# A change to a kernel

A Trainium2 kernel in Tile. Each change is traced through the code before it is run; then its result is given, and at the end why.

## The inputs

From the reference program:

~~~python
D_MODEL = 1024
BATCH = 1
SEQ = 1024
DEPTH = 1
CHUNK = 64
N_META = 16
Q_BLOCK = 128
D_CONV = 512
CONV_WIDTH = 31
N_HEADS = 8
QK_NOPE = 64
QK_ROPE = 32
V_HEAD = 64
D_ATTN = N_HEADS * V_HEAD
Q_LORA = 384
KV_LORA = 256
ROPE_THETA = 10000.0
D_MIX = D_CONV + D_ATTN
D_IN = 2 * D_CONV + Q_LORA + KV_LORA + QK_ROPE
D_FF = 2816
FFN_CONV_WIDTH = 3
EPS = 1e-6
NEG = -1e30
kernel_name = 'hymba_conformer_mla_convffn_block'
_first_inputs = setup_inputs
_narrow_inputs = setup_inputs
~~~

The reference program's inputs, by name, type and shape:

~~~text
x: float32 [1, 1024, 1024]
meta_tokens: float32 [16, 1024]
mix_norm_g: float32 [1, 1024]
w_in: float32 [1, 1024, 1696]
q_norm_g: float32 [1, 384]
w_uq: float32 [1, 384, 768]
kv_norm_g: float32 [1, 256]
w_ukv: float32 [1, 256, 1024]
conv_w: float32 [1, 31, 512]
conv_b: float32 [1, 512]
conv_ln_g: float32 [1, 512]
conv_ln_b: float32 [1, 512]
conv_out_g: float32 [1, 512]
attn_out_g: float32 [1, 512]
w_out: float32 [1, 1024, 1024]
ffn_norm_g: float32 [1, 1024]
w_ffn_up: float32 [1, 1024, 5632]
ffn_conv_w: float32 [1, 3, 5632]
ffn_conv_b: float32 [1, 5632]
w_ffn_down: float32 [1, 2816, 1024]
final_norm_g: float32 [1024]
~~~

## The kernel

This version passes the check below. Parts that the changes do not touch are left out, as marked.

~~~python
from contextlib import ExitStack
import numpy as np
import concourse.bass as bass
import concourse.tile as tile
from concourse import mybir
from concourse.masks import make_identity
from concourse._compat import with_exitstack
F32 = mybir.dt.float32
F32R = mybir.dt.float32r
I32 = mybir.dt.int32
AF = mybir.ActivationFunctionType
ALU = mybir.AluOpType
AX = mybir.AxisListType
PSUM = bass.MemoryType.PSUM
DRAM = bass.MemoryType.DRAM
P = 128
D = 1024
SEQ = 1024
NMETA = 16
T = NMETA + SEQ
TP = T + 16
Q0 = 14
NQ = T - Q0
CHUNK = 64
DC = 512
NTAP = 31
H = 8
DN = 64
DR = 32
DV = 64
QL = 384
KL = 256
FF = 2816
NFF = FF // P
EPS = 1e-6
NEG = -(2.0 ** 100)
SCALE = float((DN + DR) ** -0.5)
ROPE_THETA = 10000.0
NPAGES = 43
KT = [(0, 80)] + [(80 + 128 * i, 128) for i in range(7)] + [(976, 80)]
KG = [(0, 3), (3, 6), (6, 9)]
QT = [(16 + 128 * j, 128) for j in range(8)]
BLK = [(14, 336), (336, 720), (720, 1040)]
UNITS = [
    [(14, 336), (336, 720), (720, 1040)],
    [(80, 560), (560, 1040)],
    [(208, 620), (620, 1040)],
    [(336, 720), (720, 1040)],
    [(464, 720), (720, 1040)],
    [(592, 1040)],
    [(720, 1040)],
    [(848, 1040)],
    [(912, 1040)],
]
UCH = [(0, 342), (342, 684), (684, 1026)]
def mask_rows():
    pos = np.arange(TP)
    chunk = np.where(pos < NMETA, 0, 1 + (pos - NMETA) // CHUNK)
    real = pos < T
    qrows, krows = [], []
    for c in range(16):
        qrows.append(chunk == c)
        krows.append(chunk == c + 1)
    for qc, kc in (((3,), (4, 5)), ((9,), (10, 11)), ((14, 15), (16,))):
        qrows.append(np.isin(chunk, qc))
        krows.append(np.isin(chunk, kc))
    qm = np.where(np.array(qrows) & real, np.float32(NEG), np.float32(0)).astype(np.float32)
    km = (np.array(krows + [np.ones(TP, bool)]) & real).astype(np.float32)
    return qm, km
NMASK = 19
RM = DN + DR + NMASK
def rope_tables():
    inv_freq = (1.0 / (np.float32(ROPE_THETA) ** (np.arange(0, DR, 2, dtype=np.float32) / np.float32(DR)))).astype(np.float32)
    ang = np.arange(TP, dtype=np.float32)[:, None] * inv_freq[None, :]
    return np.cos(ang).astype(np.float32), np.sin(ang).astype(np.float32)
@with_exitstack
def block_kernel(ctx: ExitStack, tc: tile.TileContext, a: dict, out: bass.AP):
    nc = tc.nc
    V, S, G, PE, SY = nc.vector, nc.scalar, nc.gpsimd, nc.tensor, nc.sync
    cpool = ctx.enter_context(tc.tile_pool(name="consts", bufs=1))
    pages = ctx.enter_context(tc.tile_pool(name="pages", bufs=NPAGES))
    tiny = ctx.enter_context(tc.tile_pool(name="tiny", bufs=16))
    psum = ctx.enter_context(tc.tile_pool(name="psum", bufs=8, space=PSUM))
    dram = ctx.enter_context(tc.tile_pool(name="dram", bufs=1, space=DRAM))
    front = ExitStack()
    small = front.enter_context(tc.tile_pool(name="small", bufs=2))
    make = ExitStack()
    early = make.enter_context(tc.tile_pool(name="early", bufs=3))
    prob = []
    back = []
    cnt = [0]
    def nm(s):
        cnt[0] += 1
        return f"{s}_{cnt[0]}"
    def page(name, shape, dt=F32):
        return pages.tile(shape, dt, name=nm(name), tag="pg")
    def aux(name, shape, dt=F32):
        if not back:
            return page(name, shape, dt)
        return back[0].tile(shape, dt, name=nm(name), tag="aux")
    def halfpage(name, shape):
        return small.tile(shape, F32, name=nm(name), tag="half", bufs=1)
    def ea(name, tag, shape):
        return early.tile(shape, F32, name=nm(name), tag=tag)
    def pb(name, tag, shape, dt=F32):
        return prob[0].tile(shape, dt, name=nm(name), tag=tag, bufs=3 if tag == "p32" else 4)
    def ti(name, n=16):
        return tiny.tile([P, n], F32, name=nm(name), tag="ti")
    def bank(name):
        return psum.tile([P, 512], F32, name=nm(name), tag="b")
    def f(x):
        return x.bitcast(F32)
    ident = cpool.tile([P, P], F32, name="ident")
    make_identity(nc, ident)
    cosq = cpool.tile([P, 9, 16], F32, name="cosq")
    mixT = cpool.tile([P, 8], F32, name="mixT")
    sinq = cpool.tile([P, 9, 16], F32, name="sinq")
    krall = early.tile([P, 9, 2, 16], F32, name="krall", bufs=1)
    G.memset(krall, 0.0)
    latT = cpool.tile([P, 5], F32, name="latT")
    outT = cpool.tile([P, 8], F32, name="outT")
    convw = cpool.tile([P, 4, NTAP + 1], F32, name="convw")
    convc = cpool.tile([P, 4, 15], F32, name="convc")
    ffnw = cpool.tile([P, 2 * NFF, 4], F32, name="ffnw")
    def transpose(dst, src, n):
        PE.transpose(out=dst, in_=src, identity=ident[:n, :n])
    def mm3(ps, terms, first=True, last=True):
        n = len(terms)
        for i, (wh, wl, xh, xl) in enumerate(terms):
            PE.matmul(ps, lhsT=wh, rhs=xh, start=(first and i == 0), stop=False)
            PE.matmul(ps, lhsT=wh, rhs=xl, start=False, stop=False)
            PE.matmul(ps, lhsT=wl, rhs=xh, start=False, stop=(last and i == n - 1))
    def split_ps(hi, lo, ps):
        S.activation(hi, ps, AF.Copy)
        V.tensor_tensor(lo, ps, f(hi), ALU.subtract)
    epst = cpool.tile([P, 1], F32, name="epst")
    G.memset(epst, EPS)
    def rsqrt(r, ss, scale, w, n=P, eps=EPS, root=False, eng=V):
        v, t = ti("v", w)[:n], ti("t", w)[:n]
        if root:
            S.activation(t, ss, AF.Sqrt, scale=scale, bias=epst[:n])
            V.reciprocal(r, t)
        else:
            i = ti("i", w)[:n]
            V.tensor_scalar(v, ss, scale, eps, ALU.mult, ALU.add)
            V.tensor_scalar(i.bitcast(I32), v.bitcast(I32), 1, None, ALU.logical_shift_right)
            V.tensor_scalar(r.bitcast(I32), i.bitcast(I32), -1, 0x5F3759DF, ALU.mult, ALU.add)
        eng.tensor_scalar(v, ss, -0.5 * scale, -0.5 * eps, ALU.mult, ALU.add)
        for _ in range(1 if root else 3):
            if w == 1:
                V.scalar_tensor_tensor(t, r, r, v, ALU.mult, ALU.mult)
            else:
                eng.tensor_tensor(t, r, r, ALU.mult)
                eng.tensor_tensor(t, t, v, ALU.mult)
            if eng is V:
                V.scalar_tensor_tensor(r, t, 1.5, r, ALU.add, ALU.mult)
            else:
                eng.tensor_scalar(t, t, 1.5, None, ALU.add)
                eng.tensor_tensor(r, t, r, ALU.mult)
    w_in_k = a["w_in"].rearrange("(k p) c -> p k c", p=P)
    queue, ready = [], {}
    def want(key, src, shape):
        queue.append((key, src, shape))
    for m in range(4):
        want(("g", m), a["w_ag"][4 + m], [P, 8, P])
        want(("a", m), a["w_ag"][m], [P, 8, P])
    for k0 in (0, 3, 6):
        kk = min(3, 8 - k0)
        want(("kv", k0), w_in_k[:, k0:k0 + kk, 2 * DC + QL:], [P, kk, KL + DR])
    for k0 in (0, 2, 4, 6):
        want(("cq", k0), w_in_k[:, k0:k0 + 2, 2 * DC:2 * DC + QL], [P, 2, QL])
        want("uqr", a["w_uqr"].rearrange("(k p) c -> p k c", p=P), [P, 3, 256])
    uqn = a["w_uqn"].rearrange("(k p) c -> p k c", p=P)
    want(("uqn", 0), uqn[:, :, :256], [P, 3, 256])
    want("uk", a["w_uk"].rearrange("(k p) c -> p k c", p=P), [P, 2, 512])
    want(("uqn", 1), uqn[:, :, 256:], [P, 3, 256])
    want("uv", a["w_uv"].rearrange("(k p) c -> p k c", p=P), [P, 2, 512])
    for k in range(8):
        want(("out", k), a["w_out"][k * P:(k + 1) * P], [P, D])
    for i in range(NFF):
        want(("up", i), a["w_up"][i], [P, 8, P])
        want(("up", NFF + i), a["w_up"][NFF + i], [P, 8, P])
    for half in range(2):
        for k in range(NFF):
            want(("down", half, k), a["w_down"][k * P:(k + 1) * P], [P, D])
    at = {key: i for i, (key, _, _) in enumerate(queue)}
    loaded, issued, raws = [0], [0], {}
    def load(upto):
        while loaded[0] < min(upto, len(queue)):
            key, src, shape = queue[loaded[0]]
            loaded[0] += 1
            raws[key] = aux("raw", shape)
            SY.dma_start(out=raws[key], in_=src)
    def fetch(upto, eng=None):
        while issued[0] < min(upto, len(queue)):
            key, src, shape = queue[issued[0]]
            issued[0] += 1
            load(issued[0])
            raw = raws.pop(key)
            new = aux if key == ("up", 2 * NFF - 1) else page
            wh, wl = new("wh", shape, F32R), new("wl", shape, F32R)
            if key[0] == "out":
                V.tensor_scalar(raw, raw, outT[:, key[1]:key[1] + 1], None, ALU.mult)
            if eng is None:
                S.activation(wh, raw, AF.Copy)
            else:
                eng.tensor_copy(wh, raw)
            G.tensor_tensor(wl, raw, f(wh), ALU.subtract)
            ready[key] = (wh, wl)
    def weight(key, ahead=3):
        fetch(at[key] + 1 + ahead)
        return ready[key]
    def load_x(i):
        pos, n = KT[i]
        xt = page("xt", [P, D])
        if i == 0:
            SY.dma_start(out=xt[:NMETA], in_=a["meta_tokens"])
            SY.dma_start(out=xt[NMETA:80], in_=a["x"][0:64])
        elif i == 8:
            G.memset(xt[64:80], 0.0)
            SY.dma_start(out=xt[:64], in_=a["x"][960:1024])
        else:
            SY.dma_start(out=xt, in_=a["x"][pos - NMETA:pos - NMETA + n])
        return xt
    ACH = [(0, 336), (336, 720), (720, 1040)]
    accs = []
    def glu(m, c, u, ahead=3):
        gh, gl = weight(("g", m), ahead)
        ah, al = weight(("a", m), ahead)
        c0, c1 = ACH[c]
        w = c1 - c0
        pg_ = bank("pg")
        mm3(pg_[:, :w], [(gh[:, k], gl[:, k], nH[k][:, c0:c1], nL[k][:, c0:c1]) for k in range(8)])
        sg = ea("sg", "sg", [P, w])
        S.activation(sg, pg_[:, :w], AF.Sigmoid)
        pa = bank("pa")
        mm3(pa[:, :w], [(ah[:, k], al[:, k], nH[k][:, c0:c1], nL[k][:, c0:c1]) for k in range(8)])
        return V.tensor_tensor(u[:, 16 + c0:16 + c1], pa[:, :w], sg, ALU.mult).ins
    def glu_page():
        u = page("u", [P, TP])
        G.memset(u[:, :16], 0.0)
        return u
    def conv31(m, u):
        acc = page("acc", [P, NQ])
        accs.append(acc)
        n = NQ // 2
        even, odd = u[:, 0:TP:2], u[:, 1:TP:2]
        y0, y1 = acc[:, 0:NQ:2], acc[:, 1:NQ:2]
        d = halfpage("d", [P, TP // 2 - 1])
        V.tensor_scalar(y1, odd[:, 15:15 + n], convw[:, m, 30:31], convw[:, m, 31:32], ALU.mult, ALU.add)
        for k in range(15):
            V.scalar_tensor_tensor(y1, odd[:, k:k + n], convc[:, m, k:k + 1], y1, ALU.mult, ALU.add)
        V.tensor_tensor(d, even[:, 1:], odd[:, :TP // 2 - 1], ALU.subtract)
        V.tensor_tensor(even, even, odd, ALU.subtract)
        for k in range(16):
            V.scalar_tensor_tensor(y0, even[:, k:k + n], convw[:, m, 2 * k:2 * k + 1], y0 if k else y1, ALU.mult, ALU.add)
        for k in range(15):
            V.scalar_tensor_tensor(y1, d[:, k:k + n], convw[:, m, 2 * k + 1:2 * k + 2], y1, ALU.mult, ALU.add)
    nH, nL = [], []
    us = []
# ... lines 261 to 263 left out
    SY.dma_start(out=mixT, in_=a["mix_norm_gT"])
# ... lines 265 to 268 left out
    def stats_x(g):
        ss, xns = ti("ss", 3), []
        stats[g] = ss, xns
        if g == 2:
            G.memset(ss, 1.0)
        for j, i in enumerate(range(*KG[g])):
            n = KT[i][1]
            xn = page("xn", [P, D])
            xns.append(xn)
            S.activation(xn[:n], x_tiles[i][:n], AF.Square, accum_out=ss[:n, j:j + 1])
            yield
    stats = {}
    def norm_x(g):
        ss, xns = stats[g]
        r = ti("r", 3)
        rsqrt(r, ss, 1.0 / D, 3, root=(g == 1))
        for j, i in enumerate(range(*KG[g])):
            n = KT[i][1]
            V.tensor_scalar(xns[j][:n], x_tiles[i][:n], r[:n, j:j + 1], None, ALU.mult)
        return xns
    def norm_each(g):
        xns = []
        for i in range(*KG[g]):
            n = KT[i][1]
            xn, ss, r = page("xn", [P, D]), ti("ss", 1), ti("r", 1)
            S.activation(xn[:n], x_tiles[i][:n], AF.Square, accum_out=ss[:n])
            rsqrt(r[:n], ss[:n], 1.0 / D, 1, n, root=True)
            V.tensor_scalar(xn[:n], x_tiles[i][:n], r[:n], None, ALU.mult)
            xns.append(xn)
        return xns
# ... lines 299 to 321 left out
        for _ in stats_x(1):
# ... lines 323 to 326 left out
        for _ in range(2):
# ... lines 328 to 335 left out
    SY.dma_start(out=convw, in_=a["conv_wb"])
    SY.dma_start(out=cosq, in_=a["cos"].rearrange("(i p) c -> p i c", p=P))
    SY.dma_start(out=sinq, in_=a["sin"].rearrange("(i p) c -> p i c", p=P))
    SY.dma_start(out=latT, in_=a["lat_gT"])
    SY.dma_start(out=outT, in_=a["out_gT"])
    SY.dma_start(out=ffnw, in_=a["ffn_conv_wb"])
# ... lines 342 to 352 left out
    def glu3(c):
        if c == 0:
            us.append(glu_page())
        glu(3, c, us[-1])
        if c == 2:
            conv31(3, us[-1])
    def rope(dst, ps, i, n, g):
        ta = ea("ropea", "ta", [P, g, 2, 16])
        tb = ea("ropeb", "tb", [P, g, 2, 16])
        cb = cosq[:n, i, :].unsqueeze(1).unsqueeze(1).broadcast_to([n, g, 2, 16])
        sb = sinq[:n, i, :].unsqueeze(1).broadcast_to([n, g, 16])
        V.tensor_tensor(ta[:n], ps, cb, ALU.mult)
        V.tensor_tensor(tb[:n, :, 0, :], ps[:, :, 1, :], sb, ALU.mult)
        V.tensor_tensor(tb[:n, :, 1, :], ps[:, :, 0, :], sb, ALU.mult)
        G.tensor_tensor(dst[:, :, 0, :], ta[:n, :, 0, :], tb[:n, :, 0, :], ALU.subtract)
        G.tensor_tensor(dst[:, :, 1, :], ta[:n, :, 1, :], tb[:n, :, 1, :], ALU.add)
    class Latent:
        def __init__(self, name, width, step, extra):
            self.name, self.width, self.step, self.extra = name, width, step, extra
            self.tot = width + extra
            self.cH, self.cL = [], []
            self.work = {}
# ... lines 375 to 441 left out
    def rot_multiply(g, odd):
        rts = []
        wrh, wrl = weight("uqr", 4)
        for i in range(*KG[g]):
            pos, n = KT[i]
            ps = bank("pr")
            mm3(ps[:n, :256], [(cqH[k][:, pos:pos + n], cqL[k][:, pos:pos + n], wrh[:, k], wrl[:, k]) for k in range(3)])
            rt = ea("rt", "odd" if odd else "even", [P, 256])
            rope(rt[:n].rearrange("p (g x c) -> p g x c", g=H, x=2), ps[:n, :256].rearrange("p (g x c) -> p g x c", g=H, x=2), i, n, H)
            rts.append(rt)
        return rts
# ... lines 453 to 466 left out
    def rot(g, odd):
        rts[g] = rot_multiply(g, odd)
# ... lines 469 to 476 left out
    for i, step in enumerate(steps):
# ... lines 478 to 480 left out
    qmask_d = dram.tile([NMASK, TP], F32, name="qmask_d")
    kmask_d = dram.tile([NMASK + 1, TP], F32, name="kmask_d")
    SY.dma_start(out=qmask_d, in_=a["qmask"])
    SY.dma_start(out=kmask_d, in_=a["kmask"])
    qh_d = dram.tile([H, DN + DR, T], F32, name="qh_d")
    ql_d = dram.tile([H, DN + DR, T], F32, name="ql_d")
    kh_d = dram.tile([H, DN, TP], F32, name="kh_d")
    kl_d = dram.tile([H, DN, TP], F32, name="kl_d")
    krh_d = dram.tile([DR, TP], F32, name="krh_d")
    krl_d = dram.tile([DR, TP], F32, name="krl_d")
    SY.dma_start(out=krh_d, in_=f(kvH[2]))
    SY.dma_start(out=krl_d, in_=f(kvL[2]))
    mix_a_pages, mix_b_pages = {}, {}
    def mix_page(pages_, t, name):
        j = t // 2
        if j not in pages_:
            pages_[j] = page(name, [P, 2, DC] if t < 8 else [2, 1, DC])
        return pages_[j]
    def mixa(t):
        return mix_page(mix_a_pages, t, "mixa")[:P if t < 8 else 2, t % 2]
    def mixb(t):
        return mix_page(mix_b_pages, t, "mixb")[:P if t < 8 else 2, t % 2]
    first = []
# ... lines 504 to 517 left out
        SY.dma_start(out=f(kh)[DN:DN + DR], in_=krh_d)
        SY.dma_start(out=f(qh)[DN + DR:RM, Q0:T], in_=qmask_d[:, Q0:T])
        SY.dma_start(out=f(kh)[DN + DR:RM + 1], in_=kmask_d)
# ... lines 521 to 527 left out
        SY.dma_start(out=f(kl)[DN:], in_=krl_d)
        return qh, ql, kh, kl
    def spill_rotary():
        for h in range(2, H):
            q, r0 = h // 4, slice((h % 4) * DR, (h % 4 + 1) * DR)
            SY.dma_start(out=qh_d[h, DN:, Q0:T], in_=f(rqH[q])[r0, Q0:T])
            SY.dma_start(out=ql_d[h, DN:, Q0:T], in_=f(rqL[q])[r0, Q0:T])
    anchor = [None]
    def max_pass(tiles):
# ... lines 537 to 555 left out
        pt = bank("mt")
        PE.transpose(out=pt[:9, :P], in_=m, identity=ident)
        mr = small.tile([9, P], F32R, name=nm("mr"), tag="mr")
        S.activation(mr, pt[:9, :P], AF.Copy, scale=-1.0)
        SY.dma_start(out=f(qh)[RM:RM + 1, 16:T], in_=f(mr)[:8])
        shifts.append(SY.dma_start(out=f(qh)[RM:RM + 1, Q0:16], in_=f(mr)[8:9, :2]).ins)
    stream = [(h, i, c0, c1) for h in range(H) for i in range(9) for c0, c1 in UNITS[i]]
    LAST = (2, 5, 8)
    accb, oTs, probs = {}, {}, {}
    def score(u):
        h, i, c0, c1 = u
# ... lines 567 to 569 left out
        R = DN + DR
        ps = bank("st")
# ... lines 572 to 586 left out
    PLV = [4, 4, 4, 3, 3, 2, 2, 2]
    def weigh(u):
        h, i, c0, c1 = u
# ... lines 590 to 593 left out
        for b, (lo, hi) in enumerate(BLK):
# ... lines 595 to 604 left out
            if i == LAST[b]:
                if b == 0:
                    oTs[h] = page("oT", [DV + 1, TP])
                S.activation(oTs[h][:, lo:hi], accb[h, b][:DV + 1, :hi - lo], AF.Copy)
    def collect(h):
        oT = oTs.pop(h)
        for t0, t1 in ((0, 4), (4, 8), (8, 9)):
            pt = bank("ot")
            pv = pt.rearrange("p (t d) -> p t d", d=P)
            for t in range(t0, t1):
                q, n = (16 + 128 * t, P) if t < 8 else (Q0, 2)
                transpose(pv[:n, t - t0, :DV + 1], oT[:, q:q + n], DV + 1)
            n = P if t0 < 8 else 2
            rc = ti("rc", 4)
            V.reciprocal(rc[:n, :t1 - t0], pv[:n, :t1 - t0, DV])
            for t in range(t0, t1, 2):
                m = min(2, t1 - t)
                dst = mix_page(mix_b_pages, t, "mixb")[:n, :m, h * DV:(h + 1) * DV]
                V.tensor_tensor(dst, pv[:n, t - t0:t - t0 + m, :DV], rc[:n, t - t0:t - t0 + m].unsqueeze(2).broadcast_to([n, m, DV]), ALU.mult)
    def pair(pr):
        for kind in ((1, 0) if pr == 0 else (0, 1)):
            if kind == 0:
                wh, wl = weight(("uqn", pr // 2), 1)
                o = (pr % 2) * P
                terms = [(wh[:, k, o:o + P], wl[:, k, o:o + P], cqH[k], cqL[k]) for k in range(3)]
                chunks = [(14, 356), (356, 698), (698, 1040)]
            else:
                wh, wl = weight("uk", 1)
                o = pr * P
                terms = [(wh[:, k, o:o + P], wl[:, k, o:o + P], kvH[k], kvL[k]) for k in range(2)]
                chunks = [(0, 352), (352, 704), (704, 1056)]
            sh, sl = page("sh", [P, TP], F32R), page("sl", [P, TP], F32R)
            for c0, c1 in chunks:
                ps = bank("pq")
                mm3(ps[:, :c1 - c0], [(w0, w1, xh[:, c0:c1], xl[:, c0:c1]) for w0, w1, xh, xl in terms])
                split_ps(sh[:, c0:c1], sl[:, c0:c1], ps[:, :c1 - c0])
                yield
            if pr == 0:
                first.insert(0, (sh, sl))
            elif pr == 3:
                late.append((kind, sh, sl))
            else:
                spill(pr, kind, sh, sl)
    late, shifts = [], []
    def spill(pr, kind, sh, sl):
        for j in range(2):
            h, rows = 2 * pr + j, slice(j * DN, (j + 1) * DN)
            if kind == 0:
                SY.dma_start(out=qh_d[h, :DN, Q0:T], in_=f(sh)[rows, Q0:T])
                SY.dma_start(out=ql_d[h, :DN, Q0:T], in_=f(sl)[rows, Q0:T])
            else:
                SY.dma_start(out=kh_d[h], in_=f(sh)[rows])
                SY.dma_start(out=kl_d[h], in_=f(sl)[rows])
    order = [8, 0, 1, 2, 3, 4, 5, 6, 7]
    def conv_branch():
        lng = page("lng", [P, D])
        SY.dma_start(out=lng[:, :DC], in_=a["conv_ln_g"].partition_broadcast(P))
        SY.dma_start(out=lng[:, DC:], in_=a["conv_ln_b"].partition_broadcast(P))
        mv, rv = ti("mv", 18), ti("rv", 9)
        mvv = mv.rearrange("p (t c) -> p t c", c=2)
        G.memset(mv, 1.0)
        for t in order:
            q, n = (2 + 128 * t, P) if t < 8 else (0, 2)
            y = mixa(t)
            pt = bank("ut")
            for c in range(4):
                transpose(pt[:n, c * P:(c + 1) * P], accs[c][:, q:q + n], P)
            st = ti("st", 6)
            V.bn_stats(st[:n], pt[:n])
            V.bn_aggr(mvv[:n, t], st[:n])
            V.scalar_tensor_tensor(y, pt[:n], mvv[:n, t, 0:1], lng[:n, :DC], ALU.subtract, ALU.mult)
            yield
        rsqrt(rv, mvv[:, :, 1], 1.0, 9)
        yield
        for t in order:
            n = P if t < 8 else 2
            y = mixa(t)
            V.scalar_tensor_tensor(y, y, rv[:n, t:t + 1], lng[:n, DC:], ALU.mult, ALU.add)
            th = page("th", [P, DC])
            S.activation(th[:n], y, AF.Tanh, scale=0.5)
            V.scalar_tensor_tensor(y, th[:n], 1.0, y, ALU.add, ALU.mult)
            yield
    h_d = dram.tile([SEQ, D], F32, name="h_d")
    KP = [(0, 3), (3, 6), (6, 8)]
    n2H, n2L = [None] * 3, [None] * 3
    def mix_part(t, g, mH, mL):
        n = P if t < 8 else 2
        y = (mixb if g else mixa)(t)
        pt = bank("mt")
        pv = pt.rearrange("p (k c) -> p k c", c=P)
        for k in range(4):
            transpose(pv[:, k, :n], y[:, k * P:(k + 1) * P], n)
        ks = slice(4 * g, 4 * g + 4)
        if t == 8:
            split_ps(mH[:, ks, :n], mH[:, ks, LOW:LOW + n], pv[:, :, :n])
        else:
            split_ps(mH[:, ks], mL[:, ks], pv)
    mixes = {}
    LOW = 32
    ra, rb = ti("ra", 9), ti("rb", 9)
    def branch_norm(r, mix, eps):
        ss = ti("ss", 9)
        G.memset(ss, 1.0)
        for t in order:
            n = P if t < 8 else 2
            j = halfpage("junk", [P, DC])
            S.activation(j[:n], mix(t), AF.Square, accum_out=ss[:n, t:t + 1])
        rsqrt(r, ss, 1.0 / DC, 9, eps=eps)
    def mix_a(t):
        mH = page("mH", [P, 8, P], F32R)
        if t == 8:
            G.memset(f(mH), 0.0)
            mL = None
        else:
            mL = page("mL", [P, 8, P], F32R)
        mixes[t] = (mH, mL)
        mix_part(t, 0, mH, mL)
    def mix_b(t):
        mix_part(t, 1, *mixes[t])
    def up_row(m):
        return aux("row", [P, NQ])
    def up_mm(m, row, c):
        held = 18 + (m if m < NFF else m - NFF + 1) + 2 * (m < 2 * NFF - 1)
        wh, wl = weight(("up", m), max(m == NFF - 1, min(3, (NPAGES - held) // 2)))
        c0, c1 = UCH[c]
        ps = bank("up")
        mm3(ps[:, :342], [(wh[:, k], wl[:, k], n2H[c][k // 3][:, k % 3], n2L[c][k // 3][:, k % 3]) for k in range(8)])
        S.activation(row[:, c0:c1], ps[:, :342], AF.Copy)
    def up_all(m):
        row = up_row(m)
        for c in range(3):
            up_mm(m, row, c)
        return row
    def project(t, g):
        mH, mL = mixes[t]
        pss = [bank("po") for _ in range(2)]
        for hf in range(2):
            cs = slice(hf * 512, hf * 512 + 512)
            ws = [weight(("out", k), 0) for k in range(4 * g, 4 * g + 4)]
            if t < 8:
                mm3(pss[hf], [(mH[:, 4 * g + k], mL[:, 4 * g + k], wh[:, cs], wl[:, cs]) for k, (wh, wl) in enumerate(ws)])
            else:
                for k, w in enumerate(ws):
                    for j in range(2):
                        PE.matmul(pss[hf], lhsT=mH[:, 4 * g + k], rhs=w[j][:, cs], start=(k + j == 0), stop=(k == 3 and j == 1))
        return pss
    def residual(t):
        q, n = (2 + 128 * t, P) if t < 8 else (0, 2)
        ht = aux("ht", [P, D])
        if t < 8:
            SY.dma_start(out=ht, in_=a["x"][t * P:(t + 1) * P])
        else:
            SY.dma_start(out=ht[:2], in_=a["meta_tokens"][14:16])
        return t, q, n, ht
    def add_branch(t, q, n, ht, pss, r):
        for hf in range(2):
            cs = slice(hf * 512, hf * 512 + 512)
            V.scalar_tensor_tensor(ht[:n, cs], pss[hf][:n], r[:n, t:t + 1], ht[:n, cs], ALU.mult, ALU.add)
            if t == 8:
                lo = page("lo", [n, 512])
                S.activation(lo, pss[hf][LOW:LOW + n], AF.Copy)
                V.scalar_tensor_tensor(ht[:n, cs], lo, r[:n, t:t + 1], ht[:n, cs], ALU.mult, ALU.add)
    def ffn_norm(t, q, n, ht):
        if t < 8:
            SY.dma_start(out=h_d[t * P:(t + 1) * P], in_=ht)
        n2 = aux("n2", [P, D])
        ss, r = ti("ss", 1), ti("r", 1)
        S.activation(n2[:n], ht[:n], AF.Square, accum_out=ss[:n])
        rsqrt(r[:n], ss[:n], 1.0 / D, 1, n)
        V.scalar_tensor_tensor(n2[:n], ht[:n], r[:n], ffng[:n], ALU.mult, ALU.mult)
        return q, n, n2
    def spread(q, n, n2):
        for g, (k0, k1) in enumerate(KP):
            pt = bank("nt")
            pv = pt.rearrange("p (k c) -> p k c", c=P)
            for k in range(k0, k1):
                transpose(pv[:, k - k0, :n], n2[:n, k * P:(k + 1) * P], n)
            for c, (c0, c1) in enumerate(UCH):
                b0, b1 = max(c0, q), min(c1, q + n)
                if b0 >= b1:
                    continue
                if n2H[c] is None:
                    n2H[c], n2L[c] = [None] * 3, [None] * 3
                if n2H[c][g] is None:
                    n2H[c][g] = page("n2H", [P, k1 - k0, 342], F32R)
                    n2L[c][g] = page("n2L", [P, k1 - k0, 342], F32R)
                split_ps(n2H[c][g][:, :, b0 - c0:b1 - c0], n2L[c][g][:, :, b0 - c0:b1 - c0], pv[:, :k1 - k0, b0 - q:b1 - q])
    slots = {}
    for j, _ in enumerate(pair(0)):
        if j == 4:
            rot_transpose(2, rts[2])
    slots[0], slots[1] = load_head(0), load_head(1)
    spill_rotary()
    for _ in pair(1):
        pass
    fill = max_pass(slots[0])
    for pr in (2, 3):
        for j, _ in enumerate(pair(pr)):
            next(fill, None)
            if pr == 3 and j % 2 == 0:
                next(fill, None)
    wvh, wvl = weight("uv", 0)
    vH, vL = [], []
    for i in range(9):
        if i == 3:
            next(fill, None)
        pos, n = KT[i]
        j = i % 2
# ... lines 813 to 821 left out
        G.memset(f(l_)[:, j, :, DV:], 0.0)
        ps = bank("pv")
        mm3(ps[:n], [(kvH[k][:, pos:pos + n], kvL[k][:, pos:pos + n], wvh[:, k], wvl[:, k]) for k in range(2)])
        pv = ps[:n].rearrange("p (h d) -> p h d", h=H)
        split_ps(h_[:n, j, :, :DV], l_[:n, j, :, :DV], pv)
    for _ in fill:
        pass
    make.close()
    prob.append(front.enter_context(tc.tile_pool(name="prob", bufs=4)))
    LAG = 4
    side = conv_branch()
    SIDE = [10 + 3 * i for i in range(10)] + [40 + 4 * i for i in range(10)]
    fill = iter(())
    for g in range(len(stream) + LAG):
        if g < len(stream):
            u = stream[g]
            h = u[0]
            if g == 0 or stream[g - 1][0] != h:
                if g == 0:
                    with tc.issue_after(shifts[0]):
                        for kind, sh, sl in late:
                            spill(3, kind, sh, sl)
                        slots[2] = load_head(2)
                elif h + 2 < H:
                    slots[h + 2] = load_head(h + 2)
                fill = max_pass(slots[h + 1]) if h + 1 < H else iter(())
                if h >= 5:
                    fetch(at[("out", 0)] + (2, 5, 8)[h - 5], V)
            score(u)
            next(fill, None)
            next(fill, None)
            if g in SIDE:
                with tc.issue_after(anchor[0]):
                    next(side, None)
        if g >= LAG:
            u = stream[g - LAG]
            weigh(u)
            if g - LAG + 1 == len(stream):
                for _ in side:
                    pass
                front_half = []
                for t in (8, 0):
                    mix_a(t)
                    front_half.append((residual(t), project(t, 0)))
                branch_norm(ra, mixa, 4 * EPS)
            if g - LAG + 1 == len(stream) or stream[g - LAG + 1][0] != u[0]:
                slots.pop(u[0])
                collect(u[0])
    branch_norm(rb, mixb, EPS)
    front.close()
    back.append(ctx.enter_context(tc.tile_pool(name="aux", bufs=6)))
    ffng = page("ffng", [P, D])
    SY.dma_start(out=ffng, in_=a["ffn_norm_g"].partition_broadcast(P))
    mix_b(8)
    mix_b(0)
    prev = []
    for j, t in enumerate(order):
        if j == 7:
            fetch(at["up", 0] + 2)
        if j + 2 < 9:
            mix_a(order[j + 2])
            mix_b(order[j + 2])
        cur, pss = front_half.pop(0) if j < 2 else (residual(t), project(t, 0))
        add_branch(*cur, pss, ra)
        pss = project(t, 1)
        mixes.pop(t)
        add_branch(*cur, pss, rb)
        prev.append(cur)
        if len(prev) > 2:
            spread(*ffn_norm(*prev.pop(0)))
    while len(prev) > 1:
        spread(*ffn_norm(*prev.pop(0)))
    last = ffn_norm(*prev[0])
    rows = {0: up_row(0), NFF: up_row(NFF)}
    for m, c in ((0, 0), (0, 1), (NFF, 0)):
        up_mm(m, rows[m], c)
    spread(*last)
    for m, c in ((0, 2), (NFF, 1), (NFF, 2)):
        up_mm(m, rows[m], c)
    def conv3(m, row):
        tg = page("tg", [P, SEQ]) if m < NFF else aux("tv", [P, SEQ])
        V.tensor_scalar(tg, row[:, 2:2 + SEQ], ffnw[:, m, 2:3], ffnw[:, m, 3:4], ALU.mult, ALU.add)
        V.scalar_tensor_tensor(tg, row[:, 1:1 + SEQ], ffnw[:, m, 1:2], tg, ALU.mult, ALU.add)
        V.scalar_tensor_tensor(tg, row[:, 0:SEQ], ffnw[:, m, 0:1], tg, ALU.mult, ALU.add)
        return tg
    gated = []
    for i in range(NFF):
        tg = conv3(i, rows.get(i) or up_all(i))
        S.activation(tg, tg, AF.Silu)
        tv = conv3(NFF + i, rows.get(NFF + i) or up_all(NFF + i))
        V.tensor_tensor(tg, tg, tv, ALU.mult)
        gated.append(tg)
    fg = page("fg", [P, D])
    SY.dma_start(out=fg, in_=a["final_norm_g"].partition_broadcast(P))
    gps = {}
    def gate_split(half, k):
        gp = page("gp", [P, 2, 512], F32R)
        src = gated[k][:, half * 512:half * 512 + 512]
        S.activation(gp[:, 0], src, AF.Copy)
        V.tensor_tensor(gp[:, 1], src, f(gp)[:, 0], ALU.subtract)
        gps[half, k] = gp
    dsteps = [(half, k) for half in range(2) for k in range(NFF)]
    for s in dsteps[:2]:
        gate_split(*s)
    def down(ps, half, t, c0, c1, k0, k1, first, last):
        ts_ = slice(t * P, (t + 1) * P)
        terms = []
        for k in range(k0, k1):
            (wh, wl), gp = ready["down", half, k], gps[half, k]
            terms.append((gp[:, 0, ts_], gp[:, 1, ts_], wh[:, c0:c1], wl[:, c0:c1]))
        mm3(ps[:, :c1 - c0], terms, first, last)
    ENDK = 4
    for half in range(2):
        accd = [bank("pd") for _ in range(8)]
        hts = []
        for k in range(NFF):
            weight(("down", half, k), 2)
            s = half * NFF + k
            if s + 2 < len(dsteps):
                gate_split(*dsteps[s + 2])
            if k < NFF - ENDK:
                for t in range(4):
                    for hf in range(2):
                        ends = half == 1 and t == 3 and hf == 1 and k == NFF - ENDK - 1
                        down(accd[2 * t + hf], half, t, hf * 512, hf * 512 + 512, k, k + 1, k == 0, ends)
            if k >= NFF - 8 and k % 2 == 0:
                r0 = (half * 4 + len(hts)) * P
                ht = page("hr", [P, D])
                SY.dma_start(out=ht, in_=h_d[r0:r0 + P])
                hts.append(ht)
        for t in range(4):
            r0 = (half * 4 + t) * P
            ht, o = hts[t], page("o", [P, D])
            ss, r = ti("ss", 4), ti("r", 1)
            last = half == 1 and t == 3
            cuts = [(0, 512), (512, 768), (768, D)] if last else [(0, 512), (512, D)]
            if last:
                V.tensor_tensor(ht[:, 512:], accd[7], ht[:, 512:], ALU.add)
            for j, (c0, c1) in enumerate(cuts):
                own = last and j > 0
                ps = bank("pd") if own else accd[2 * t + j]
                down(ps, half, t, c0, c1, NFF - ENDK, NFF, own, True)
                V.tensor_tensor(ht[:, c0:c1], ps[:, :c1 - c0], ht[:, c0:c1], ALU.add)
                S.activation(o[:, c0:c1], ht[:, c0:c1], AF.Square, accum_out=ss[:, j:j + 1])
            for j in range(1, len(cuts)):
                V.tensor_tensor(ss[:, :1], ss[:, :1], ss[:, j:j + 1], ALU.add)
            rsqrt(r, ss[:, :1], 1.0 / D, 1, root=True)
            for c0 in (0, 512):
                cs = slice(c0, c0 + 512)
                V.scalar_tensor_tensor(o[:, cs], ht[:, cs], r, fg[:, cs], ALU.mult, ALU.mult)
                SY.dma_start(out=out[r0:r0 + P, cs], in_=o[:, cs])
def lay_out(i):
    c = np.ascontiguousarray
    g = {k: np.asarray(v) for k, v in i.items()}
    w_in = g["w_in"][0]
    r = {
        "x": c(g["x"][0]), "meta_tokens": c(g["meta_tokens"]), "w_in": c(w_in),
        "w_ag": c(w_in[:, :2 * DC].reshape(8, P, 8, P).transpose(2, 1, 0, 3)),
        "w_out": c(g["w_out"][0]), "w_down": c(g["w_ffn_down"][0]),
        "w_up": c(g["w_ffn_up"][0].reshape(8, P, 2 * NFF, P).transpose(2, 1, 0, 3)),
    }
    for n in ("conv_ln_g", "conv_ln_b", "ffn_norm_g"):
# ... lines 984 to 996 left out
    fw = np.concatenate([g["ffn_conv_w"][0], g["ffn_conv_b"]], axis=0)
    r["ffn_conv_wb"] = c(fw.reshape(4, 2 * NFF, P).transpose(2, 1, 0))
    cos, sin = rope_tables()
    ct, st = np.zeros((9, P, 16), np.float32), np.zeros((9, P, 16), np.float32)
# ... lines 1001 to 1005 left out
def kernel(**inputs):
    import concourse.bacc as bacc
    from concourse.bass_utils import run_bass_kernel_spmd
    arrays = lay_out(inputs)
    nc = bacc.Bacc("TRN2", target_bir_lowering=False, num_devices=1)
    aps = {k: nc.dram_tensor(k, v.shape, mybir.dt.from_np(v.dtype), kind="ExternalInput").ap() for k, v in arrays.items()}
    out = nc.dram_tensor("out", (SEQ, D), F32, kind="ExternalOutput").ap()
    with tile.TileContext(nc, schedule_with_timeline_sim=True) as tc:
        block_kernel(tc, aps, out)
    r = run_bass_kernel_spmd(nc, [arrays], core_ids=[0])
    return r.results[0]["out"].reshape(1, SEQ, D)
~~~

## The check

Each version is built for the chip and then run in the instruction-level simulator with its race detector on. The run must end, and the outputs must be finite and agree with the reference within bounds. A version can fail by a data race, a semaphore race, a deadlock, NaN or inf, wrong values, a read of memory that it has not written, or a refusal by the build. The simulator fills memory that was never written with NaN and refuses most reads of bytes that still belong to an earlier tile. Tile gives a tile its slot at its first write; tiles of one tag take their slots in the order in which the code first writes them, while other ready work may be reordered; a deadlock over slots is found when the kernel is built.

## Change 1, to the kernel above

~~~diff
--- before.py
+++ after.py
@@ -52,7 +52,8 @@
     [(848, 1040)],
     [(912, 1040)],
 ]
-UCH = [(0, 342), (342, 684), (684, 1026)]
+SCH = [(0, 258), (258, 514)]
+HALF = 514
 def mask_rows():
     pos = np.arange(TP)
     chunk = np.where(pos < NMETA, 0, 1 + (pos - NMETA) // CHUNK)
@@ -177,9 +178,6 @@
     want("uv", a["w_uv"].rearrange("(k p) c -> p k c", p=P), [P, 2, 512])
     for k in range(8):
         want(("out", k), a["w_out"][k * P:(k + 1) * P], [P, D])
-    for i in range(NFF):
-        want(("up", i), a["w_up"][i], [P, 8, P])
-        want(("up", NFF + i), a["w_up"][NFF + i], [P, 8, P])
     for half in range(2):
         for k in range(NFF):
             want(("down", half, k), a["w_down"][k * P:(k + 1) * P], [P, D])
@@ -197,8 +195,7 @@
             issued[0] += 1
             load(issued[0])
             raw = raws.pop(key)
-            new = aux if key == ("up", 2 * NFF - 1) else page
-            wh, wl = new("wh", shape, F32R), new("wl", shape, F32R)
+            wh, wl = page("wh", shape, F32R), page("wl", shape, F32R)
             if key[0] == "out":
                 V.tensor_scalar(raw, raw, outT[:, key[1]:key[1] + 1], None, ALU.mult)
             if eng is None:
@@ -685,20 +682,20 @@
             V.scalar_tensor_tensor(y, th[:n], 1.0, y, ALU.add, ALU.mult)
             yield
     h_d = dram.tile([SEQ, D], F32, name="h_d")
-    KP = [(0, 3), (3, 6), (6, 8)]
-    n2H, n2L = [None] * 3, [None] * 3
-    def mix_part(t, g, mH, mL):
+    def mix_part(t, g):
         n = P if t < 8 else 2
         y = (mixb if g else mixa)(t)
+        m = page("mx", [P, 2, 4, P], F32R)
+        mixes[t, g] = m
         pt = bank("mt")
         pv = pt.rearrange("p (k c) -> p k c", c=P)
         for k in range(4):
             transpose(pv[:, k, :n], y[:, k * P:(k + 1) * P], n)
-        ks = slice(4 * g, 4 * g + 4)
         if t == 8:
-            split_ps(mH[:, ks, :n], mH[:, ks, LOW:LOW + n], pv[:, :, :n])
+            G.memset(f(m)[:, 0], 0.0)
+            split_ps(m[:, 0, :, :n], m[:, 0, :, LOW:LOW + n], pv[:, :, :n])
         else:
-            split_ps(mH[:, ks], mL[:, ks], pv)
+            split_ps(m[:, 0], m[:, 1], pv)
     mixes = {}
     LOW = 32
     ra, rb = ti("ra", 9), ti("rb", 9)
@@ -710,43 +707,110 @@
             j = halfpage("junk", [P, DC])
             S.activation(j[:n], mix(t), AF.Square, accum_out=ss[:n, t:t + 1])
         rsqrt(r, ss, 1.0 / DC, 9, eps=eps)
-    def mix_a(t):
-        mH = page("mH", [P, 8, P], F32R)
-        if t == 8:
-            G.memset(f(mH), 0.0)
-            mL = None
-        else:
-            mL = page("mL", [P, 8, P], F32R)
-        mixes[t] = (mH, mL)
-        mix_part(t, 0, mH, mL)
-    def mix_b(t):
-        mix_part(t, 1, *mixes[t])
-    def up_row(m):
-        return aux("row", [P, NQ])
-    def up_mm(m, row, c):
-        held = 18 + (m if m < NFF else m - NFF + 1) + 2 * (m < 2 * NFF - 1)
-        wh, wl = weight(("up", m), max(m == NFF - 1, min(3, (NPAGES - held) // 2)))
-        c0, c1 = UCH[c]
-        ps = bank("up")
-        mm3(ps[:, :342], [(wh[:, k], wl[:, k], n2H[c][k // 3][:, k % 3], n2L[c][k // 3][:, k % 3]) for k in range(8)])
-        S.activation(row[:, c0:c1], ps[:, :342], AF.Copy)
-    def up_all(m):
-        row = up_row(m)
-        for c in range(3):
-            up_mm(m, row, c)
-        return row
+    xs, bf = {}, {}
+    zero = cpool.tile([P, 4, 2], F32, name="zero")
+    G.memset(zero, 0.0)
+    def operand(c, name):
+        if (c, name) not in xs:
+            w = SCH[c][1] - SCH[c][0]
+            xs[c, name] = page("x" + name + "h", [P, 4, w], F32R), page("x" + name + "l", [P, 4, w], F32R)
+        return xs[c, name]
+    def put(c, name, cols, src):
+        h, l = operand(c, name)
+        split_ps(h[:, :, cols], l[:, :, cols], src)
+    def spread_first(c, o, n, pvs):
+        cols = slice(o, o + n)
+        if c not in bf:
+            w = SCH[c][1] - SCH[c][0]
+            bf[c] = [page("bf", [P, 4, w]) for _ in range(2)]
+        for g, name in enumerate(("B11", "B21")):
+            put(c, name, cols, pvs[g])
+            S.activation(bf[c][g][:, :, cols], pvs[g], AF.Copy)
+    def spread_second(c, o, n, b12, b22):
+        cols = slice(o, o + n)
+        b11, b21 = (b[:, :, cols] for b in bf[c])
+        ta, tb = page("ta", [P, 2, 4, P]), page("tb", [P, 2, 4, P])
+        t1, t2, t3, t4 = (x[:, j, :, :n] for x in (ta, tb) for j in range(2))
+        V.tensor_tensor(t1, b12, b11, ALU.subtract)
+        V.tensor_tensor(t2, b22, t1, ALU.subtract)
+        put(c, "B22", cols, b22)
+        G.tensor_tensor(t3, t2, b11, ALU.subtract)
+        G.tensor_tensor(t4, b21, t2, ALU.subtract)
+        for name, x in (("T1", t1), ("T2", t2), ("T3", t3), ("T4", t4)):
+            put(c, name, cols, x)
+    def load_up(m):
+        raw = aux("raw", [P, 8, P])
+        SY.dma_start(out=raw, in_=a["w_up"][m])
+        return raw
+    def up_weights(i, raws_):
+        ra_, rb_ = raws_
+        a11, a12, a21, a22 = ra_[:, 0:4], ra_[:, 4:8], rb_[:, 0:4], rb_[:, 4:8]
+        sa, sb = page("sa", [P, 2, 4, P]), page("sb", [P, 2, 4, P])
+        s1, s2, s3, s4 = sa[:, 0], sa[:, 1], sb[:, 0], sb[:, 1]
+        W = {}
+        def make(name, src):
+            W[name] = page("uw", [P, 2, 4, P], F32R)
+            split_ps(W[name][:, 0], W[name][:, 1], src)
+        make("A11", a11)
+        yield W
+        V.tensor_tensor(s3, a11, a21, ALU.subtract)
+        make("S3", s3)
+        yield W
+        V.tensor_tensor(s1, a21, a22, ALU.add)
+        make("S1", s1)
+        yield W
+        V.tensor_tensor(s2, s1, a11, ALU.subtract)
+        make("S2", s2)
+        yield W
+        make("A12", a12)
+        yield W
+        make("A22", a22)
+        yield W
+        V.tensor_tensor(s4, a12, s2, ALU.subtract)
+        make("S4", s4)
+        yield W
+    def up_pair(W, rows, c, step):
+        w = SCH[c][1] - SCH[c][0]
+        o1 = SCH[c][0]
+        skip = 2 if c == 0 else 0
+        o2 = HALF + (0 if c == 0 else 256)
+        first, second = slice(o1, o1 + w), slice(o2, o2 + 256)
+        b1, b2, b3, b4 = (bank("up") for _ in range(4))
+        tmp = page("tmp", [P, 3, 258])
+        p1, u2, u3 = (tmp[:, j, :w] for j in range(3))
+        def product(ps, wn, xn, fresh):
+            (xh, xl), wt = xs[c, xn], W[wn]
+            for k in range(4):
+                for wj, x in ((0, xh), (0, xl), (1, xh)):
+                    PE.matmul(ps[:, :w], lhsT=wt[:, wj, k], rhs=x[:, k], start=(fresh and k == 0 and wj == 0 and x is xh),
+                              stop=(k == 3 and wj == 1), skip_group_check=True)
+            step()
+        product(b1, "A11", "B11", True)
+        S.activation(p1, b1[:, :w], AF.Copy)
+        product(b3, "S3", "T3", True)
+        product(b4, "S1", "T1", True)
+        product(b1, "S2", "T2", False)
+        S.activation(u2, b1[:, :w], AF.Copy)
+        V.tensor_tensor(u3, b3[:, :w], u2, ALU.add)
+        V.tensor_tensor(rows[1][:, second], b4[:, skip:w], u3[:, skip:], ALU.add)
+        product(b2, "A12", "B21", True)
+        V.tensor_tensor(rows[0][:, first], b2[:, :w], p1, ALU.add)
+        product(b3, "A22", "T4", False)
+        V.tensor_tensor(rows[1][:, first], b3[:, :w], u2, ALU.add)
+        product(b4, "S4", "B22", False)
+        V.tensor_tensor(rows[0][:, second], b4[:, skip:w], u2[:, skip:], ALU.add)
     def project(t, g):
-        mH, mL = mixes[t]
+        m = mixes.pop((t, g))
         pss = [bank("po") for _ in range(2)]
         for hf in range(2):
             cs = slice(hf * 512, hf * 512 + 512)
             ws = [weight(("out", k), 0) for k in range(4 * g, 4 * g + 4)]
             if t < 8:
-                mm3(pss[hf], [(mH[:, 4 * g + k], mL[:, 4 * g + k], wh[:, cs], wl[:, cs]) for k, (wh, wl) in enumerate(ws)])
+                mm3(pss[hf], [(m[:, 0, k], m[:, 1, k], wh[:, cs], wl[:, cs]) for k, (wh, wl) in enumerate(ws)])
             else:
                 for k, w in enumerate(ws):
                     for j in range(2):
-                        PE.matmul(pss[hf], lhsT=mH[:, 4 * g + k], rhs=w[j][:, cs], start=(k + j == 0), stop=(k == 3 and j == 1))
+                        PE.matmul(pss[hf], lhsT=m[:, 0, k], rhs=w[j][:, cs], start=(k + j == 0), stop=(k == 3 and j == 1))
         return pss
     def residual(t):
         q, n = (2 + 128 * t, P) if t < 8 else (0, 2)
@@ -772,23 +836,22 @@
         S.activation(n2[:n], ht[:n], AF.Square, accum_out=ss[:n])
         rsqrt(r[:n], ss[:n], 1.0 / D, 1, n)
         V.scalar_tensor_tensor(n2[:n], ht[:n], r[:n], ffng[:n], ALU.mult, ALU.mult)
-        return q, n, n2
-    def spread(q, n, n2):
-        for g, (k0, k1) in enumerate(KP):
-            pt = bank("nt")
-            pv = pt.rearrange("p (k c) -> p k c", c=P)
-            for k in range(k0, k1):
-                transpose(pv[:, k - k0, :n], n2[:n, k * P:(k + 1) * P], n)
-            for c, (c0, c1) in enumerate(UCH):
-                b0, b1 = max(c0, q), min(c1, q + n)
-                if b0 >= b1:
-                    continue
-                if n2H[c] is None:
-                    n2H[c], n2L[c] = [None] * 3, [None] * 3
-                if n2H[c][g] is None:
-                    n2H[c][g] = page("n2H", [P, k1 - k0, 342], F32R)
-                    n2L[c][g] = page("n2L", [P, k1 - k0, 342], F32R)
-                split_ps(n2H[c][g][:, :, b0 - c0:b1 - c0], n2L[c][g][:, :, b0 - c0:b1 - c0], pv[:, :k1 - k0, b0 - q:b1 - q])
+        return t, q, n, n2
+    def spread(t, q, n, n2):
+        pvs = []
+        for g in range(2):
+            pv = bank("nt").rearrange("p (k c) -> p k c", c=P)
+            for k in range(4):
+                transpose(pv[:, k, :n], n2[:n, (4 * g + k) * P:(4 * g + k + 1) * P], n)
+            pvs.append(pv[:, :, :n])
+        if t == 8:
+            spread_first(0, 0, n, pvs)
+        elif t < 4:
+            spread_first(t // 2, (2, 130, 0, 128)[t], n, pvs)
+        else:
+            spread_second((t - 4) // 2, (2, 130, 0, 128)[t - 4], n, *pvs)
+            if t == 4:
+                spread_second(0, 0, 2, zero, zero)
     slots = {}
     for j, _ in enumerate(pair(0)):
         if j == 4:
@@ -861,7 +924,7 @@
                     pass
                 front_half = []
                 for t in (8, 0):
-                    mix_a(t)
+                    mix_part(t, 0)
                     front_half.append((residual(t), project(t, 0)))
                 branch_norm(ra, mixa, 4 * EPS)
             if g - LAG + 1 == len(stream) or stream[g - LAG + 1][0] != u[0]:
@@ -869,54 +932,74 @@
                 collect(u[0])
     branch_norm(rb, mixb, EPS)
     front.close()
-    back.append(ctx.enter_context(tc.tile_pool(name="aux", bufs=6)))
+    back.append(ctx.enter_context(tc.tile_pool(name="aux", bufs=7)))
     ffng = page("ffng", [P, D])
     SY.dma_start(out=ffng, in_=a["ffn_norm_g"].partition_broadcast(P))
-    mix_b(8)
-    mix_b(0)
-    prev = []
+    mix_part(8, 1)
+    mix_part(0, 1)
+    prev, firsts = [], {}
+    def first_branch(t):
+        cur, pss = front_half.pop(0) if front_half else (residual(t), project(t, 0))
+        add_branch(*cur, pss, ra)
+        firsts[t] = cur
+    raws_up = {}
+    done_a = 0
     for j, t in enumerate(order):
-        if j == 7:
-            fetch(at["up", 0] + 2)
+        while done_a < min(9, j + 4):
+            if done_a > 1:
+                mix_part(order[done_a], 0)
+            first_branch(order[done_a])
+            done_a += 1
         if j + 2 < 9:
-            mix_a(order[j + 2])
-            mix_b(order[j + 2])
-        cur, pss = front_half.pop(0) if j < 2 else (residual(t), project(t, 0))
-        add_branch(*cur, pss, ra)
-        pss = project(t, 1)
-        mixes.pop(t)
-        add_branch(*cur, pss, rb)
+            mix_part(order[j + 2], 1)
+        cur = firsts.pop(t)
+        add_branch(*cur, project(t, 1), rb)
         prev.append(cur)
         if len(prev) > 2:
             spread(*ffn_norm(*prev.pop(0)))
-    while len(prev) > 1:
+    raws_up[0] = load_up(0), load_up(NFF)
+    while prev:
         spread(*ffn_norm(*prev.pop(0)))
-    last = ffn_norm(*prev[0])
-    rows = {0: up_row(0), NFF: up_row(NFF)}
-    for m, c in ((0, 0), (0, 1), (NFF, 0)):
-        up_mm(m, rows[m], c)
-    spread(*last)
-    for m, c in ((0, 2), (NFF, 1), (NFF, 2)):
-        up_mm(m, rows[m], c)
     def conv3(m, row):
-        tg = page("tg", [P, SEQ]) if m < NFF else aux("tv", [P, SEQ])
-        V.tensor_scalar(tg, row[:, 2:2 + SEQ], ffnw[:, m, 2:3], ffnw[:, m, 3:4], ALU.mult, ALU.add)
+        tg = page("tg", [P, SEQ])
+        S.activation(tg, row[:, 2:2 + SEQ], AF.Identity, scale=ffnw[:, m, 2:3], bias=ffnw[:, m, 3:4])
         V.scalar_tensor_tensor(tg, row[:, 1:1 + SEQ], ffnw[:, m, 1:2], tg, ALU.mult, ALU.add)
         V.scalar_tensor_tensor(tg, row[:, 0:SEQ], ffnw[:, m, 0:1], tg, ALU.mult, ALU.add)
         return tg
-    gated = []
+    gated_d = dram.tile([NFF, P, SEQ], F32, name="gated_d")
+    def start_pair(i):
+        if i < NFF and i not in raws_up:
+            raws_up[i] = load_up(i), load_up(NFF + i)
+        return up_weights(i, raws_up.pop(i)) if i < NFF else iter(())
+    W = None
+    for W in start_pair(0):
+        pass
     for i in range(NFF):
-        tg = conv3(i, rows.get(i) or up_all(i))
+        ahead = start_pair(i + 1)
+        rows = [page("row", [P, NQ]) for _ in range(2)]
+        up_pair(W, rows, 0, lambda: None)
+        nxt = []
+        def step():
+            for w_ in ahead:
+                nxt.append(w_)
+                break
+        up_pair(W, rows, 1, step)
+        for w_ in ahead:
+            nxt.append(w_)
+        if nxt:
+            W = nxt[-1]
+        tg = conv3(i, rows[0])
         S.activation(tg, tg, AF.Silu)
-        tv = conv3(NFF + i, rows.get(NFF + i) or up_all(NFF + i))
+        tv = conv3(NFF + i, rows[1])
         V.tensor_tensor(tg, tg, tv, ALU.mult)
-        gated.append(tg)
+        SY.dma_start(out=gated_d[i], in_=tg)
     fg = page("fg", [P, D])
     SY.dma_start(out=fg, in_=a["final_norm_g"].partition_broadcast(P))
     gps = {}
     def gate_split(half, k):
         gp = page("gp", [P, 2, 512], F32R)
-        src = gated[k][:, half * 512:half * 512 + 512]
+        src = page("gt", [P, 512])
+        SY.dma_start(out=src, in_=gated_d[k][:, half * 512:half * 512 + 512])
         S.activation(gp[:, 0], src, AF.Copy)
         V.tensor_tensor(gp[:, 1], src, f(gp)[:, 0], ALU.subtract)
         gps[half, k] = gp
~~~

### Trace

1. Diff in order.
   - `UCH` is replaced by `SCH = [(0,258),(258,514)]` and `HALF = 514`.
   - The "up" entries leave the weight queue, and `fetch` always takes `page`.
   - `mix_part` makes one page `mx` [P,2,4,P] per (t, g).
   - `up_row`, `up_mm` and `up_all` give way to `operand`, `put`, `spread_first`, `spread_second`, `load_up`, `up_weights` and `up_pair` (tag "pg", tag "aux", four banks), plus a const tile `zero` [P,4,2].
   - `project` pops `mixes[t, g]`; `ffn_norm` also returns t; `spread` uses two banks of four transposes.
   - Pool `aux` goes from `bufs=6` to `bufs=7`.
   - The main loop runs the first branch ahead. `conv3` starts on ScalarE. Gated rows go to DRAM `gated_d`, and `gate_split` reads them back.

2. Algebra of the seven products. Do they give the four blocks? With `t1 = b12-b11`, `t2 = b22-t1`, `t3 = t2-b11 = b22-b12` and `t4 = b21-t2`, and s3 = a11-a21, s1 = a21+a22, s2 = s1-a11, s4 = a12-s2:
   - b1 holds P1, then P1+S2T2, which is u2.
   - b3 holds S3T3, so u3 = u2+S3T3.
   - b4 holds S1T1, and u3+b4 is block 22.
   - b2+p1 is block 11.
   - b3 after `A22*T4`, plus u2, is block 21; t4's sign is flipped, so the addition is right.
   - b4 after `S4*B22`, plus u2, is block 12.

   All four match.

3. PSUM bits. `product(b1,"S2","T2",False)` sends no start. The Trainium skill's PSUM page says a matmul without `first_mm` adds where the bit is set and that engine reads leave bits alone. The fresh product set the bits on columns 0..w, and the later one covers the same columns in its own bank. Sums stay intact, and the width 258 fits 512.

4. Columns. t=8 writes chunk 0 at 0..2, t=0 at 2..130, and t=1 at 130..258; t=2 and t=3 fill chunk 1 at 0..128 and 128..256. Second halves: t=4 at 2 and t=5 at 130 of chunk 0, t=6 and t=7 in chunk 1. Columns 0..2 of the second operands come from `spread_second(0, 0, 2, zero, zero)`, after t=8 has filled `bf[0]`. Outputs: c=0 writes 0..258 and, skipping 2, 514..770; c=1 writes 258..514 and 770..1026. The total is NQ = 1026, so every row column is written before `conv3` reads `2:2+1024`.

5. Operand legality. `V.tensor_tensor(t1, b12, b11)` and the t2 line have one PSUM input each. The two GpSimd lines take t2, b11 and b21, all SBUF. `put` with SBUF sources is ordinary. `zero` is written by `G.memset`. For t=8, `G.memset(f(m)[:, 0], 0.0)` fills half 0, and `project` reads only `m[:, 0, k]`, so the unwritten half 1 is never read. Identity with scale and bias taken from `ffnw` [P,1] slices is allowed.

6. DRAM and slots for gates. `gated_d[i]` is written whole for each i and read after the loop through a tile, so Tile orders it. Page `gt` is filled by the DMA before its read.

7. Live aux slots. The first two `ht` are pages, since `back` is empty then. At steady j the loop holds three in `firsts`, `cur` and two in `prev`, so six, and `n2` is the seventh. Seven slots just suffice without a cycle; six would not.

8. Live pages in the pair loop. Operands take 7 names x 2 x 2 chunks = 28, W takes 7, rows 2, tmp 1, sa and sb 2, tg 2: 42 of 43. Each `step()` follows the last use of the same-named W page in chunk 1, in the order A11, S3, S1, S2, A12, A22, S4, the same as the generator. So each new page follows a release. At t=4's spread: 8 operands, 4 bf, 8 out weights, ffng, 2 mx, 10 new, and ta/tb twice is 37. No slot cycle appears.

9. Space, since the pool grew. Does `bufs=7` fit while `pages`, `consts` and `tiny` stay open? In bytes per partition:
   - pages: `page("u", [P, TP])` is 1056*4 = 4224, and 43 slots are 181632.
   - consts, each rounded to 32: 512+576+32+576+32+32+512+256+704+32 = 3264, plus `zero` 32 = 3296.
   - tiny: the largest printed is `ti("mv", 18)`, 72 rounded to 96, times 16 = 1536.
   - sum: 186464.

   The Trainium skill's SBUF page gives 224 KiB active less 16 KiB of descriptor scratch, about 208 KiB = 212992. That leaves 26528.

10. The aux slot. Its tiles are now `ht`, `n2` and `raw`, each 1024*4 = 4096, as `row` moved to `page`. Seven slots are 28672, and 186464+28672 = 215136, which is 2144 over. Before the change: `row` was 1026*4 = 4104, rounded to 4128, times 6 = 24768; 186432+24768 = 211200, which fits with 1792 spare. The old numbers agree with a 208 KiB ceiling.

11. Does anything give the bytes back? `front.close()` has already released `small` and `prob`, and `make.close()` released `early`. `pages`, `tiny` and `cpool` are entered on `ctx` and live to the end. `NPAGES = 43` is not in the diff, and the 4224-byte page is still required by `u`, `acc`'s neighbours and `oT`. Hidden lines could only raise the slot sizes or add consts. The sum is therefore a lower bound.

12. Weighing. Algebra, columns, PSUM accumulation and slot order all hold. The one fault found is the seventh aux slot: about 2 KiB past the usable partition, independent of schedule, and met when the pool is placed, before any simulation. The residual doubt is that the page says "about" 208 KiB. The forecast is a refusal by the build for lack of SBUF space.

Verdict before the run: the build refuses it (chance of passing: 13 in 100).

### Result

The version was refused by the build.

~~~text
ValueError: Not enough space for pool "aux" with 28 kb per partition, max_allocated=0 in MemoryType.SB. There was 25.25 kb per partition left
  Pool allocated at kernel.py:935
  line 1097, in kernel: block_kernel(tc, aps, out)
~~~

## Trying a fix

Steps 9 and 10 found this: seven 4096-byte `aux` slots are the message's 28 kb, against 25.25 kb left. Six take 24 kb, but step 7 needs seven. A repair can rehouse one tile; moving `n2` to `pages` keeps the look-ahead of `j + 4`.

~~~diff
--- before.py
+++ after.py
@@ -832,5 +832,5 @@
         if t < 8:
             SY.dma_start(out=h_d[t * P:(t + 1) * P], in_=ht)
-        n2 = aux("n2", [P, D])
+        n2 = page("n2", [P, D])
         ss, r = ti("ss", 1), ti("r", 1)
         S.activation(n2[:n], ht[:n], AF.Square, accum_out=ss[:n])
@@ -933,5 +933,5 @@
     branch_norm(rb, mixb, EPS)
     front.close()
-    back.append(ctx.enter_context(tc.tile_pool(name="aux", bufs=7)))
+    back.append(ctx.enter_context(tc.tile_pool(name="aux", bufs=6)))
     ffng = page("ffng", [P, D])
     SY.dma_start(out=ffng, in_=a["ffn_norm_g"].partition_broadcast(P))
~~~

Six slots fit with 1.25 kb to spare. The live `ht` tiles in `aux` peak at six, for t=1 to 6; t=7 comes after `ffn_norm` has finished with t=1. With `n2` added, step 8's 37 pages become 38 of 43, and the pair loop holds no `n2`. What remains is what the refusal hid: `up_pair`, its accumulation flags and the accuracy of the seven products have not yet run. Chance of passing: 77 in 100.

The patched version passed the check.

The run confirms that the pool fits, that the hidden kernel code builds and that its outputs agree; it was not run on a chip. The patch cures the fault and gives up the change's seventh `aux` slot: `n2` now competes for `pages`, while the look-ahead of `j + 4` and `len(prev) > 2` stay. "37 pages become 38" inherits step 8's "2 mx", where only t=7's is left. No run tested either hunk alone.

## Why change 1 failed

A pool must fit in what the still-open pools leave of the partition; the rule comes from the message. Here `consts`, `pages` and `tiny` are still open. In the passing kernel `bufs=6` protected the pool, even with the 4104-byte `row` padded to 4128: 24768 bytes. Lowering the count alone would likely have locked up over slots (not run).

On a chip. The build refuses this version, so no program exists and nothing reaches a chip.

The trace in hindsight. The trace's verdict was right, and steps 9 and 10 decided it: the 28672-byte demand is exact. Step 9's "That leaves 26528" is false: the build found 25856, which is 672 bytes less, and no printed line shows where they go. It follows that step 10's "2144 over" should be 2816, that its "fits with 1792 spare" should be 1120 (25856 + 32 for `zero` - 24768), and that step 12's "about 2 KiB" is 2.75 KiB. Step 11 rightly called the sum a lower bound. Step 7's count of seven holds on recount. Step 8's "2 mx" at t=4's spread is one too many: by j=7 only t=7's second page is waiting. The slip is harmless, as it errs upward.

To carry over. When a change raises a pool's `bufs` or enlarges a tile in it, and SBUF is nearly full, multiply the slot count of each of its tags by that tag's largest padded tile and compare the sum with what the still-open pools leave; then count whether fewer live tiles in that pool would let the old `bufs` stand.
